# A change to a kernel

A Trainium2 kernel in raw Bass. Each change is traced through the code before it is run; then its result is given, and at the end why.

## The inputs

From the reference program:

~~~python
D_MODEL = 1024
BATCH = 1
SEQ = 512
DEPTH = 1
MIX_WIDTH = D_MODEL
SGU_WIDTH = MIX_WIDTH // 2
SGU_HEADS = 4
SGU_HEAD_DIM = SGU_WIDTH // SGU_HEADS
SGU_CHUNK = 128
RET_WIDTH = MIX_WIDTH - SGU_WIDTH
RET_HEADS = 4
RET_HEAD_DIM = RET_WIDTH // RET_HEADS
RET_CHUNK = 128
ROPE_BASE = 10000.0
IN_WIDTH = 2 * SGU_WIDTH + 4 * RET_WIDTH
IN_SPLITS = (SGU_WIDTH, 2 * SGU_WIDTH, 2 * SGU_WIDTH + RET_WIDTH,
             2 * SGU_WIDTH + 2 * RET_WIDTH, 2 * SGU_WIDTH + 3 * RET_WIDTH)
PEER_HEADS = 8
PEER_N_KEYS = 128
PEER_N_EXPERTS = PEER_N_KEYS * PEER_N_KEYS
PEER_TOPK = 16
PEER_QUERY_DIM = 256
PEER_KEY_DIM = PEER_QUERY_DIM // 2
PEER_TOKEN_BLOCK = 128
LN_EPS = 1e-5
GN_EPS = 1e-5
DEEPNORM_ALPHA = (2.0 * DEPTH) ** 0.25
DEEPNORM_BETA = (8.0 * DEPTH) ** -0.25
kernel_name = "hybrid_sgu_retention_peer_deepnorm"
_drawn_inputs = setup_inputs
def setup_inputs(seed: int = 0) -> dict:
    key = jax.random.key(seed)
    ks = jax.random.split(key, 20)
    f32 = jnp.float32
    nrm = lambda k, shape, scale: jax.random.normal(k, shape, f32) * scale
    base_decay = jnp.asarray(np.log(2.0 ** (5.0 + np.arange(RET_HEADS)) - 1.0), f32)
    return {
        "x": jax.random.normal(ks[0], (BATCH, SEQ, D_MODEL), f32),
        "w_in": nrm(ks[1], (DEPTH, D_MODEL, IN_WIDTH), D_MODEL ** -0.5),
        "sgu_ln_w": 1.0 + nrm(ks[2], (DEPTH, SGU_WIDTH), 0.02),
        "sgu_ln_b": nrm(ks[3], (DEPTH, SGU_WIDTH), 0.02),
        "sgu_w_s": nrm(ks[4], (DEPTH, SGU_HEADS, SGU_CHUNK, SGU_CHUNK), SGU_CHUNK ** -0.5),
        "sgu_b": 1.0 + nrm(ks[5], (DEPTH, SGU_HEADS, SGU_CHUNK), 0.02),
        "ret_decay_fwd": base_decay[None] + nrm(ks[6], (DEPTH, RET_HEADS), 0.05),
        "ret_decay_bwd": base_decay[None] + nrm(ks[7], (DEPTH, RET_HEADS), 0.05),
        "ret_gn_w": 1.0 + nrm(ks[8], (DEPTH, RET_WIDTH), 0.02),
        "w_out": nrm(ks[9], (DEPTH, MIX_WIDTH, D_MODEL), DEEPNORM_BETA * MIX_WIDTH ** -0.5),
        "ln1_w": 1.0 + nrm(ks[10], (DEPTH, D_MODEL), 0.02),
        "ln1_b": nrm(ks[11], (DEPTH, D_MODEL), 0.02),
        "peer_w_q": nrm(ks[12], (DEPTH, D_MODEL, PEER_HEADS * PEER_QUERY_DIM), D_MODEL ** -0.5),
        "peer_sub_keys": nrm(ks[13], (DEPTH, PEER_HEADS, 2, PEER_N_KEYS, PEER_KEY_DIM), PEER_KEY_DIM ** -0.5),
        "peer_u": nrm(ks[14], (DEPTH, PEER_N_EXPERTS, D_MODEL), D_MODEL ** -0.5),
        "peer_v": nrm(ks[15], (DEPTH, PEER_N_EXPERTS, D_MODEL), DEEPNORM_BETA),
        "ln2_w": 1.0 + nrm(ks[16], (DEPTH, D_MODEL), 0.02),
        "ln2_b": nrm(ks[17], (DEPTH, D_MODEL), 0.02),
    }
def setup_inputs(seed=0):
    import zlib
    import numpy as np
    out = dict(_drawn_inputs(seed))
    spreads = {}
    factors = {'sgu_ln_w': 3.209,
     'sgu_ln_b': 3.275,
     'sgu_b': 3.139,
     'ret_gn_w': 3.358,
     'ln2_w': 2.855,
     'ln2_b': 2.874}
    for name, (base, spread) in spreads.items():
        noise = np.random.default_rng([zlib.crc32(name.encode()), seed]).standard_normal(out[name].shape)
        drawn = base * np.exp(spread * noise) if base else spread * noise
        out[name] = __import__('jax').numpy.asarray(drawn.astype(out[name].dtype))
    for name, factor in factors.items():
        out[name] = (out[name] * factor).astype(out[name].dtype)
    return out
~~~

## The kernel

This version passes the check below. Parts that the changes do not touch are left out, as marked.

~~~python
import numpy as np
import concourse.bass as bass
from concourse import mybir
from contextlib import ExitStack
P = 128
SEQ, D = 512, 1024
NT = SEQ // P
KC = D // P
GW = 512
HEADS = 4
PH, TOPK, NK = 8, 16, 128
RING = 6
TILE0 = 4
ZSTAT_ROW = 272
GATHERED = 2
GUNITS = GATHERED * PH
DENSE = (NT - GATHERED) * P
HALF = NK // 2
DPAIRS = 4
FILL = list(range(16, HALF)) + list(range(16))
ROWS = GUNITS * TOPK
GROUPS = DENSE // 8
LAG = 2 * TOPK
EARLY = 4
EARLY_STEP = 16 * EARLY // GROUPS
LATE = HALF // 2 - EARLY
ROUND_ROW = 84
FIRST_ROWS = 9
CHOICES_ROW = 24
LATER_CHOICES = {ROUND_ROW + 1: 7, ROUND_ROW + 6: 8, ROUND_ROW + 12: 9, ROUND_ROW + 18: 10, ROUND_ROW + 24: 11, ROUND_ROW + 90: 12}
QUARTER = HALF // 2
TEAMS = DENSE // 16
SPREAD = ((1, 0), (1, 1))
def team_rows(r, s):
    first = {(0, 1): ROUND_ROW + 1, (1, 0): ROUND_ROW + 31, (1, 1): ROUND_ROW + 61}[r, s]
    return [first + m * 15 // 8 for m in range(TEAMS)]
def teams_after(n):
    return [(r, s, m) for r, s in SPREAD for m, row in enumerate(team_rows(r, s)) if row == n]
def products_after(n):
    return [k for k in range(HALF // 2) if n == team_rows(1, 1)[0] + (k + 2) * 15 // 8]
def sequence(r, n):
    if n < HALF:
        return n if r == 0 else HALF + n - 2 * LATE if n >= 2 * LATE else 2 * HALF + 2 * EARLY + n
    return 2 * HALF * r + n + (2 * EARLY if r == 0 else 0)
SEQUENCE = sorted((sequence(r, n), r, n) for r in range(2) for n in range(0, 2 * HALF, 2))
def chosen_before(n):
    units = [LATER_CHOICES[n]] if n in LATER_CHOICES else []
    if n % TOPK == 2 and n // TOPK + 2 < GUNITS and n // TOPK + 2 not in LATER_CHOICES.values():
        units.append(n // TOPK + 2)
    if n >= CHOICES_ROW and (n - CHOICES_ROW) % 2 == 0 and (n - CHOICES_ROW) // 2 < DENSE // P * PH:
        units.append(GUNITS + (n - CHOICES_ROW) // 2)
    return units
BATCH = 4
WIDE = 4
PAIRS = WIDE * TOPK + (TOPK - WIDE) * WIDE
HEAD_ORDER = list(range(TILE0, PH)) + list(range(TILE0))
ALPHA = 2.0 ** 0.25
EPS = 1e-5
SCALE = float(P) ** -0.5
STRIP = 2 * SEQ - P
NEG = -3.0e38
PIECES = 2
GATE_SCALE = 2.0 ** 14
GV, GU, GQ, GK, GRV, GG = range(6)
GROUP_COL = {GV: 512, GU: 0, GQ: 1024, GK: 1536, GRV: 2048, GG: 2560}
WRING = 4
WPART = 4
def static_jobs():
    jobs = []
    def add(kind, *arg, by):
        jobs.append((kind, arg, by))
    def split(g, *parts):
        for c in parts:
            jobs.append(("split", (g, c), None))
    def transposed(t):
        add("xT", t, 0, by="dve")
        add("xT", t, 1, by="dve")
# ... lines 78 to 109 left out
    def score(h):
        for m in range(NT):
            add("score", h, m, by="dve")
# ... lines 113 to 124 left out
    add("read", 3, by="dve")
    jobs.append(("norm", (3,), None))
    add("outA", 0, 0, by="dve")
    add("outA", 0, 1, by="dve")
    for h in range(HEADS):
        add("rT", h, by="act")
    front = len(jobs)
    for kind, *arg in (("out", 0, 0), ("out", 0, 1), ("outA", 1, 0), ("hT", 0, 0), ("hT", 0, 1),
                       ("query0", 0), ("keys0", 0), ("query0", 1), ("keys0", 1), ("outA", 1, 1),
                       ("out", 1, 0), ("out", 1, 1), ("out", 2, 0), ("out", 2, 1), ("query0", 2), ("keys0", 2),
                       ("out", 3, 0), ("dnorm", 2), ("out", 3, 1), ("query0", 3), ("keys0", 3),
                       ("hT", 1, 0), ("hT", 1, 1), ("hT", 2, 0), ("hT", 2, 1), ("dnorm", 3), ("hT", 3, 0),
                       ("hT", 3, 1)):
        if kind == "dnorm":
            jobs.append((kind, tuple(arg), None))
            continue
        add(kind, *arg, by="dve" if kind == "outA" or kind == "out" and arg[0] < GATHERED else "act")
    for t in range(GATHERED):
        jobs.append(("scale", (t,), None))
    for n in range(PH):
        if n == 4:
            jobs.append(("gelu", (0,), None))
        add("query", n, 0, by="act")
        if n:
            add("keys", n - 1, 0, by="act")
        add("query", n, 1, by="act")
        if n:
            add("keys", n - 1, 1, by="act")
    add("keys", PH - 1, 0, by="act")
    add("keys", PH - 1, 1, by="act")
    during = {(0, 2): 1, (0, 12): 2, (0, 26): 3, (1, 4): 8, (1, 11): 9, (1, 20): 10}
    def dense_first_half(r):
        for n in range(LATE if r == 1 else HALF // 2):
            if r == 1 and n < TEAMS:
                add("team", 1, 1, n, by="act")
                if n + 1 < TEAMS:
                    jobs.append(("onehot", (1, n + 1), None))
            add("act", r, n, by="act" if r == 0 else "dve")
            if (r, n) in during:
                jobs.append(("gelu", (during[r, n],), None))
            if (r, n) == (0, 21):
                jobs.append(("gates", (), None))
            if (r, n) == (0, 29):
                add("selT", 0, by="act")
                add("selT", 1, by="act")
    def gate_round():
        waiting = []
        for n in range(GROUPS):
            jobs.append(("half", (n,), None))
            while waiting and waiting[0] <= EARLY_STEP * (n - 1):
                add("act", 1, LATE + waiting.pop(0) // 16 - 1, by="dve")
            add("gate", n, by="dve")
            jobs.append(("early", (n,), None))
            if EARLY_STEP * (n + 1) // 16 > EARLY_STEP * n // 16:
                waiting.append(EARLY_STEP * (n + 1) // 16 * 16)
        for done in waiting:
            add("act", 1, LATE + done // 16 - 1, by="dve")
    def dense_second_half(r, units):
        for u in units:
            jobs.append(("gelu", (u,), None))
        if r == 0:
            jobs.append(("onehot", (0, 0), None))
        for n in range(HALF):
            if r == 0 and n >= QUARTER + 1 and (n - QUARTER) % 2:
                m = (n - QUARTER) // 2
                add("team", 1, 0, m, by="act")
                jobs.append(("onehot", divmod(m + 1, TEAMS), None))
                if m in between:
                    jobs.append(("gelu", (between[m],), None))
            jobs.append(("expert", (r, n), None))
    between = {1: 6, 9: 7}
    dense_first_half(0)
    gate_round()
    dense_second_half(0, range(4, 6))
    dense_first_half(1)
    dense_second_half(1, range(11, GUNITS))
    placed, used, n_front, n_score, n_late = [], [0] * 8, 0, 0, 0
    scoring = late = False
    for i, (kind, arg, by) in enumerate(jobs):
        if kind in ("split", "norm", "scale", "gelu", "gates", "expert", "onehot", "half", "early", "dnorm"):
            placed.append((kind, arg, by, None, None))
            continue
        if kind == "out" and arg[0] < 2:
            b, n = next((b, n) for k, a, _, b, n in placed if k == "outA" and a == arg)
            placed.append((kind, arg, by, b, n))
            continue
        scoring = scoring or kind == "score"
        b = n_front % 8
# ... lines 213 to 231 left out
def layer(nc, x, w_in, sgu_ln_w, sgu_ln_b, sgu_w_s, sgu_b, decay_fwd, decay_bwd, gn_w, w_out, ln1_w, ln1_b,
# ... lines 233 to 238 left out
    ALU, ACT = mybir.AluOpType, mybir.ActivationFunctionType
    AX = mybir.AxisListType
    JOBS, USED, FRONT = static_jobs()
    BANK = {(kind,) + arg: (b, n) for kind, arg, _, b, n in JOBS}
    TEAM = [("team",) + rs + (m,) for rs in SPREAD for m in range(TEAMS)]
    TEAM0 = {rs: k * TEAMS for k, rs in enumerate(SPREAD)}
    ctx = ExitStack()
    with ctx:
        def sb(name, shape, dt=f32):
            return ctx.enter_context(nc.sbuf_tensor(name, shape, dt))
        def sem(name):
            return ctx.enter_context(nc.semaphore(name))
        def parts(name, shape):
            with nc.sbuf_tensor(name, shape, f32r) as view:
                return view
# ... lines 254 to 258 left out
        vrow = [rows[:, 8 + s, :] for s in range(RING)]
# ... lines 260 to 263 left out
        def w_lo(g):
            return wparts[:, 2 * (g % 2), :, :]
        def w_hi(g):
            return wparts[:, 2 * (g % 2) + 1, :, :]
        def w_full(g):
            return wring[:, 2 * (g % 2), :, :]
# ... lines 270 to 274 left out
        S = pool_mem[:, 0:8192]
# ... lines 276 to 279 left out
        X = pool_mem[:, 4096:20480].rearrange("p (i n) -> p i n", i=HALF)
# ... lines 281 to 293 left out
        acc_rows = [y[:, t * D:(t + 1) * D] for t in range(GATHERED)]
# ... lines 295 to 305 left out
        lookd = wr[:, :].bitcast(bf16)
        ohi = sb("ohi", [P, 2, 2, PIECES, HALF, 4], f16)
        grid = sb("grid", [P, NK, 4], f16)
        table = sb("table", [P, TOPK, TOPK], bf16)
# ... lines 310 to 315 left out
        eqi = [work[:, 256 * k:256 * k + 256].bitcast(f16).rearrange("p (q n t) -> p q n t", q=2, t=4)
               for k in range(2)]
        ident = sb("ident", [P, P])
        zstat = sb("zstat", [P, 5, 2])
        zsum, zmean, zvar, zscale, zshift = (zstat[:, k, :] for k in range(5))
        zsq = [pool_mem[:, 4096 + a * D:4096 + (a + 1) * D] for a in range(2)]
        iota = sb("iota", [P, NK])
        dec = sb("dec", [P, 10, 2 * HEADS])
        ln_cols = dec[:, 0:2, :]
        dense_sum, dense_sq = (dec[:, 2 + k, 0:4].rearrange("p (a c) -> p a c", a=2) for k in range(2))
        dense_part, dense_mean, dense_var, dense_r, dense_shift = (dec[:, 4 + k, 0:2] for k in range(5))
        st = sb("st", [P, 8, 6])
        mv = sb("mv", [P, 8, 2])
# ... lines 329 to 335 left out
        pick = sb("pick", [P, 2, TOPK])
        best = sb("best", [P, GUNITS, TOPK])
        idx = sb("idx", [P, GUNITS, TOPK], i32)
        negmax = sb("negmax", [P, GUNITS])
        esum = sb("esum", [P, GUNITS])
        rsum = sb("rsum", [P, GUNITS])
        dots = sb("dots", [P, 4, TOPK])
        wgt = sb("wgt", [P, 2, TOPK])
# ... lines 344 to 352 left out
        ps = ctx.enter_context(nc.psum_tensor("ps", [P, 8, 512], f32))
        acc = [ps[:, 2 * k:2 * k + 2, :].rearrange("p a n -> p (a n)") for k in range(2)]
        full = [sem(f"bank_full{b}") for b in range(8)]
        free = [sem(f"bank_free{b}") for b in range(8)]
# ... lines 357 to 382 left out
        s_qh0, s_sc0 = sem("query0_ready"), sem("key_scores0_ready")
        s_best, s_exp = sem("best_ready"), sem("exp_ready")
        s_idx = sem("indices_ready")
        s_u = [sem(f"urow_gathered{s}") for s in range(RING)]
        s_v = [sem(f"vrow_gathered{s}") for s in range(RING)]
        s_dot, s_gel, s_vadd = sem("dots_done"), sem("gelu_ready"), sem("vrows_added")
        s_blk = [sem(f"blocks_loaded{s}") for s in range(DPAIRS)]
        s_vblkd = sem("v_block_used")
        s_chosen, s_off, s_dexp = sem("dense_chosen"), sem("offsets_ready"), sem("dense_exp_ready")
        s_gates, s_selT = sem("gates_ready"), sem("selT_ready")
        s_oh, s_ohl = sem("onehots_ready"), sem("last_eight_onehots_ready")
        s_ohq = sem("last_four_onehots_ready")
        s_act, s_wgtd = sem("dense_gelu_ready"), sem("dense_weights_ready")
        s_gx, s_gl = sem("gate_matrix_ready"), sem("dense_gelu_in_psum")
        s_early, s_earlyd = sem("early_gelu_ready"), sem("early_products_ready")
        s_vdone = sem("experts_added")
        s_alpha, s_zvar, s_zstat = sem("alpha_identity_ready"), sem("dense_variance_ready"), sem("dense_scale_ready")
        s_zn, s_zout = sem("dense_normalised"), sem("dense_output_ready")
        s_ln2, s_out = sem("output_ready"), sem("output_stored")
# ... lines 402 to 406 left out
        def w_low(engine, g, c):
            ks = slice(c * KC // WPART, (c + 1) * KC // WPART)
            return engine.tensor_tensor(w_lo(g)[:, ks, :], w_full(g)[:, ks, :], w_hi(g)[:, ks, :].bitcast(f32),
                                        ALU.subtract)
        block = ctx.enter_context(nc.Block())
        @block.sync
        def _(sp):
            def load_group(g, parts=range(WPART)):
                if g >= 2:
                    sp.wait_ge(s_wdone, g - 1)
                c0, n = GROUP_COL[g], KC // WPART
                for c in parts:
                    sp.dma_start(w_full(g)[:, c * n:(c + 1) * n, :], w_in3[:, c * n:(c + 1) * n, c0:c0 + GW]
                                 ).then_inc(s_w[g % 2][c], 16)
            def load_x(t):
                sp.dma_start(xh[:, t * D:(t + 1) * D], x[0, t * P:(t + 1) * P, :]).then_inc(s_x[t], 16)
# ... lines 423 to 455 left out
            def load_pair(p):
                _, r, n = SEQUENCE[p]
                if p == 0:
                    sp.wait_ge(s_sc0, TILE0)
                elif p == 2:
                    sp.wait_ge(s_wdone, 8)
                elif p == 3:
                    sp.wait_ge(s_wqd, TILE0 + PH)
                elif p >= DPAIRS:
                    _, r0, n0 = SEQUENCE[p - DPAIRS]
                    if n0 >= HALF:
                        sp.wait_ge(s_vblkd, r0 * HALF + n0 - HALF + 2)
                    else:
                        bank, used_ = BANK["act", r0, n0 // 2]
                        sp.wait_ge(full[bank], used_ + 1)
                if n < HALF:
                    src = u_pairs[(r * HALF + (FILL[n] if r == 0 else n)) // 2]
                else:
                    src = v_pairs[(r * HALF + n - HALF) // 2]
                sp.dma_start(dring[p % DPAIRS], src).then_inc(s_blk[p % DPAIRS], 16)
            for p in range(HALF + EARLY):
                load_pair(p)
            sp.wait_ge(s_best, PH)
            sp.dma_start(lnp2[:, 0, :], ln2_w[0].partition_broadcast(P)).then_inc(s_ln, 16)
            sp.dma_start(lnp2[:, 1, :], ln2_b[0].partition_broadcast(P)).then_inc(s_ln, 16)
            for p in range(HALF + EARLY, 2 * HALF):
                load_pair(p)
            for t in range(GATHERED, NT):
                for half in range(2):
                    sp.wait_ge(s_zout, 2 * (t - GATHERED) + half + 1)
                    c = half * 512
                    sp.dma_start(out3[:, t, c:c + 512], xh[:, t * D + c:t * D + c + 512]).then_inc(s_out, 16)
            sp.wait_ge(s_out, 32 * NT)
        @block.gpsimd
        def _(pool):
            nc.gpsimd.memset(ident[:], 0.0).then_inc(s_const, 1)
            nc.gpsimd.iota(iota[:], pattern=[[1, NK]], base=0, channel_multiplier=0,
                           allow_small_or_imprecise_dtypes=True).then_inc(s_const, 1)
            pool.wait_ge(s_const, 2)
            nc.gpsimd.affine_select(out=ident[:], in_=ident[:], compare_op=ALU.not_equal, fill=1.0, base=0,
                                    pattern=[[-1, P]], channel_multiplier=1).then_inc(s_const, 1)
            for g in range(GU, GG + 1):
                for c in range(WPART):
                    pool.wait_ge(s_whi, WPART * g + c + 1)
                    w_low(nc.gpsimd, g, c).then_inc(s_wlo, 1)
                if g == GK:
                    pool.wait_ge(s_mix, HEADS)
                    nc.gpsimd.iota(ahead, pattern=[[1, STRIP]], base=-(SEQ - P), channel_multiplier=-1,
                                   allow_small_or_imprecise_dtypes=True).then_inc(s_const, 1)
            pool.wait_ge(s_gain, 64)
            for t in range(NT):
                pool.wait_ge(s_gate, t + 1)
                nc.gpsimd.tensor_tensor(gate[:, t, :], gate[:, t, :], gains[:, 2, :], ALU.mult).then_inc(s_gg, 1)
            pool.wait_ge(s_gg, NT)
            for h in range(HEADS):
                pool.wait_ge(s_norm, h + 1)
                o = rnorm[:, h, :].rearrange("p (c n) -> p c n", c=NT)
                nc.gpsimd.tensor_tensor(o, o, gate[:, :, h * P:(h + 1) * P], ALU.mult).then_inc(s_rn, 1)
            pool.wait_ge(s_rT, HEADS)
            def gather_u(n):
                u, e = divmod(n, TOPK)
                if e == 0:
                    pool.wait_ge(s_idx, u + 1)
                if n >= RING:
                    pool.wait_ge(s_dot, n - RING + 1)
                nc.gpsimd.indirect_dma_start(urow[n % RING], None, peer_u2,
                                             bass.IndirectOffsetOnAxis(ap=idx[:, u, e:e + 1], axis=0)
                                             ).then_inc(s_u[n % RING], 16)
            def gather_v(n):
                u, e = divmod(n, TOPK)
                if n == 0:
                    pool.wait_ge(s_wdone, 8)
                if n >= RING:
                    pool.wait_ge(s_vadd, n - RING + 1)
                nc.gpsimd.indirect_dma_start(vrow[n % RING], None, peer_v2,
                                             bass.IndirectOffsetOnAxis(ap=idx[:, u, e:e + 1], axis=0)
                                             ).then_inc(s_v[n % RING], 16)
            for n in range(ROWS + LAG):
                if n < ROWS:
                    gather_u(n)
                if n >= LAG:
                    gather_v(n - LAG)
        @block.scalar
        def _(act):
            A = nc.scalar
            def copy(dst, src):
                return A.activation(dst, src, ACT.Copy)
            def exps(u):
                act.wait_ge(s_best, u + 1)
                A.activation(best[:, u, :], best[:, u, :], ACT.Exp, bias=negmax[:, u:u + 1],
                             accum_out=esum[:, u:u + 1]).then_inc(s_exp, 1)
            act.wait_ge(s_const, 3)
            A.activation(alpha_ident, ident[:], ACT.Copy, scale=ALPHA).then_inc(s_alpha, 1)
            A.activation(dots[:, 0, 0:1], ident[:, 0:1], ACT.Gelu)
            for kind, arg, by, b, n in JOBS:
                if kind == "scale":
                    t = arg[0]
                    act.wait_ge(s_h, 2 * t + 2)
                    A.activation(acc_rows[t], xh[:, t * D:(t + 1) * D], ACT.Copy, scale=ALPHA).then_inc(s_y, 1)
                    continue
                if kind in ("early", "expert"):
                    continue
                if kind == "dnorm":
                    a = arg[0] - GATHERED
                    act.wait_ge(s_hstat, a + 1)
                    for half in range(2):
                        z = xh[:, arg[0] * D + half * 512:arg[0] * D + half * 512 + 512]
                        A.activation(z, z, ACT.Identity, scale=dense_r[:, a:a + 1], bias=dense_shift[:, a:a + 1])
                        A.drain().then_inc(s_hz, 1)
                    continue
                if kind == "half":
                    n_ = arg[0]
# ... lines 568 to 574 left out
                    A.drain()
                    A.activation(four, four, ACT.Relu, bias=1.0, scale=-1.0).then_inc(s_ohq, 1)
                    continue
                if kind == "onehot":
# ... lines 579 to 616 left out
                elif kind == "gu":
                    A.activation(mixT[:, arg[0], :], bank, ACT.Gelu).then_inc(free[b], 1)
                    A.drain().then_inc(s_gu, 1)
                    if arg[0] == 3:
                        act.wait_ge(s_adec, 1)
                        A.activation(dec[:, 3, :], dec[:, 2, :], ACT.Exp, scale=-1.0).then_inc(s_edec, 1)
                elif kind == "qkT":
                    w, t = arg
# ... lines 625 to 689 left out
                elif kind == "act" and arg[0] == 0:
                    n_ = arg[1]
                    i = FILL[2 * n_]
                    if i == 0:
                        act.wait_ge(s_chosen, 2 * PH)
                    if i == 48:
                        act.wait_ge(s_h, 2 * GATHERED)
# ... lines 697 to 705 left out
                elif kind == "team":
                    _, s, m = arg
                    if m == 0:
                        act.wait_ge(s_vblkd, QUARTER * (s + 1))
                    A.activation(X[:, QUARTER * s:QUARTER * (s + 1), 16 * m:16 * m + 16],
                                 bank.rearrange("p (t i) -> p i t", t=16), ACT.Copy,
                                 scale=1.0 / GATE_SCALE).then_inc(free[b], 1)
                    if m == TEAMS - 1:
                        A.drain().then_inc(s_gx, 1)
# ... lines 715 to 737 left out
            for t in range(GATHERED):
                for half in range(2):
                    act.wait_ge(s_ln2, 2 * t + half + 1)
                    c = half * 512
                    act.dma_start(out3[:, t, c:c + 512], acc_rows[t][:, c:c + 512]).then_inc(s_out, 16)
        @block.vector
        def _(dve):
            V = nc.vector
# ... lines 746 to 909 left out
            def residual(t, half):
                b, n = BANK["out", t, half]
                if half == 0:
                    dve.wait_ge(s_x[t], 32)
                dve.wait_ge(full[b], n + 1)
                z = xh[:, t * D + half * 512:t * D + half * 512 + 512]
                V.scalar_tensor_tensor(z, z, ALPHA, ps[:, b, :], ALU.mult, ALU.add).then_inc(free[b], 1)
            def first_norm(t, known=0):
                fence()
                layer_norm(xh[:, t * D:(t + 1) * D], lnp[:, 0, :], lnp[:, 1, :], s_h, known).then_inc(s_h, 1)
            def dense_norm(t):
                a = t - GATHERED
                var = dense_var[:, a:a + 1]
                dve.wait_ge(s_hvar, a + 1)
                V.tensor_tensor(var, dense_sq[:, a, 0:1], dense_sq[:, a, 1:2], ALU.add)
                fence()
                V.tensor_scalar(var, var, 1.0 / D, None, ALU.mult)
                r = rstd(var, 1)
                V.tensor_copy(dense_r[:, a:a + 1], r)
                V.tensor_tensor(dense_shift[:, a:a + 1], dense_mean[:, a:a + 1], r, ALU.mult)
                fence().then_inc(s_hstat, 1)
            def top16(src, values, index, spare):
                V.max(values[:, 0:8], src)
                fence()
                V.max_index(index[:, 0:8], values[:, 0:8], src)
                V.match_replace(spare, values[:, 0:8], src, NEG)
                fence()
                V.max(values[:, 8:16], spare)
                fence()
                V.max_index(index[:, 8:16], values[:, 8:16], spare)
# ... lines 940 to 954 left out
            def positions():
                p = posb[:, 0, :, :]
                V.tensor_scalar(posab[:, 0, 0, :], pos[:, BATCH, :], 4, None, ALU.logical_shift_right)
                V.tensor_scalar(posab[:, 0, 1, :], pos[:, BATCH, :], 15, None, ALU.bitwise_and)
                fence()
                V.tensor_copy(p, posab[:, 0])
# ... lines 961 to 994 left out
            def choose_gathered(u):
# ... lines 996 to 1000 left out
                else:
                    dve.wait_ge(s_sc, 2 * PH)
                choose(S4[:, t, 2 * h:2 * h + 2, :], best[:, u, :], BATCH, False)
                positions()
# ... lines 1005 to 1008 left out
            def choose_dense(n):
                i, a = divmod(n, 2)
                h = HEAD_ORDER[i]
                dve.wait_ge(s_sc, 2 * i + 2)
                choose(S4[:, GATHERED + a, 2 * h:2 * h + 2, :], gated[:, a * PH + h, :], n % BATCH, True)
                fence().then_inc(s_chosen, 1)
                if n % BATCH == BATCH - 1:
                    pruned_positions()
                    look_up(slice(0, BATCH), lookd,
                            lambda s: sel[:, s % 2, :, HEAD_ORDER[(n - BATCH + 1 + s) // 2], :])
            def dense_offsets():
                V.tensor_copy(dsum[:], gated[:, :, 0])
                fence()
                V.tensor_tensor(gated[:], gated[:], dsum[:].unsqueeze(2).broadcast_to([P, 2 * PH, TOPK]),
                                ALU.subtract).then_inc(s_off, 1)
            def dense_gates():
                dve.wait_ge(s_dexp, 1)
                V.tensor_reduce(dsum[:], gated[:], AX.X, ALU.add)
                fence()
                V.tensor_scalar(dsum[:], dsum[:], 1.0 / GATE_SCALE, None, ALU.mult)
                fence()
                V.reciprocal(dsum[:], dsum[:])
                fence()
                V.tensor_tensor(gated[:], gated[:], dsum[:].unsqueeze(2).broadcast_to([P, 2 * PH, TOPK]),
                                ALU.mult).then_inc(s_gates, 1)
            def product_row(n):
                u, e = divmod(n, TOPK)
                dve.wait_ge(s_u[n % RING], 16 * (1 + n // RING))
                V.tensor_tensor_reduce(out=urow[n % RING], in0=urow[n % RING],
                                       in1=xh[:, u // PH * D:(u // PH + 1) * D], scale=1.0, scalar=0.0,
                                       op0=ALU.mult, op1=ALU.add, accum_out=dots[:, u % 4, e:e + 1]).then_inc(s_dot, 1)
            def weights(u):
                dve.wait_ge(s_exp, u + 1)
                V.reciprocal(rsum[:, u:u + 1], esum[:, u:u + 1])
                fence()
                dve.wait_ge(s_gel, u + 1)
                V.scalar_tensor_tensor(wgt[:, u % 2, :], dots[:, u % 4, :], rsum[:, u:u + 1], best[:, u, :],
                                       ALU.mult, ALU.mult)
                fence()
            def add_row(n):
                u, e = divmod(n, TOPK)
                t = u // PH
                if n == 0:
                    dve.wait_ge(s_y, GATHERED)
                if e == 0:
                    weights(u)
                dve.wait_ge(s_v[n % RING], 16 * (1 + n // RING))
                V.scalar_tensor_tensor(acc_rows[t], vrow[n % RING], wgt[:, u % 2, e:e + 1], acc_rows[t],
                                       ALU.mult, ALU.add).then_inc(s_vadd, 1)
                fence()
            def both(part, width):
                return part.unsqueeze(1).broadcast_to([P, 2, width, 4])
            def spread(row, n, width):
                return selT[:, row, 8 * n:8 * n + 8].rearrange("p (q t) -> p q t", q=2).unsqueeze(2).broadcast_to(
                    [P, 2, width, 4])
            def first_key(n):
                V.tensor_tensor(eqi[n % 2], spread(0, n, HALF), both(grid[:, 0:HALF, :], HALF), ALU.is_equal)
            def gate_rows(n):
                if n + 1 < GROUPS:
                    first_key(n + 1)
                V.tensor_tensor(ohj[:, n % 2, 0:1], spread(1, n, NK)[:, 0:1], both(grid[:], NK)[:, 0:1], ALU.is_equal)
                V.tensor_tensor(ohi[:, n % 2].rearrange("p q c n t -> p q c (n t)"),
                                eqi[n % 2].rearrange("p q n t -> p q (n t)").unsqueeze(2).broadcast_to(
                                    [P, 2, PIECES, HALF * 4]),
                                pieces[:, 2 * n:2 * n + 2].rearrange("p q c t -> p (q c) t").unsqueeze(2).broadcast_to(
                                    [P, 2 * PIECES, HALF, 4]), ALU.mult)
                fence().then_inc(s_oh, 1)
            def team_rows_of(r, s, m):
                g = TEAM0[r, s] + m
                keys = grid[:, r * HALF + s * QUARTER:r * HALF + (s + 1) * QUARTER, :]
                V.tensor_tensor(eq16, selT[:, 0, 16 * m:16 * m + 16].rearrange("p (q t) -> p q t", q=4).unsqueeze(
                    2).broadcast_to([P, 4, QUARTER, 4]), keys.unsqueeze(1).broadcast_to([P, 4, QUARTER, 4]),
# ... lines 1081 to 1092 left out
            def gate_pieces():
                for c in range(PIECES):
                    piece = pieces[:, :, c, :]
                    whole, rest = (gateT[k % 2].rearrange("p (g t) -> p g t", t=4) for k in (c, c + 1))
                    V.tensor_copy(piece, whole)
                    if c < PIECES - 1:
                        fence()
                        V.tensor_tensor(rest, whole, piece, ALU.subtract)
                    fence()
            def dense_weights(n):
                b, used_ = BANK["gate", n]
                dve.wait_ge(full[b], used_ + 1)
                if n == 0:
                    dve.wait_ge(s_act, 1)
                x3 = X[:, :, 8 * n:8 * n + 8]
                V.scalar_tensor_tensor(x3, ps[:, b, :].rearrange("p (t i) -> p i t", t=8), 1.0 / GATE_SCALE, x3,
                                       ALU.mult, ALU.mult).then_inc(free[b], 1)
            def gated_gelu(n):
                b, _ = BANK["act", 1, n]
                if n % TEAMS == 0:
                    dve.wait_ge(s_gx, n // TEAMS + 1)
                x3 = X[:, 2 * n:2 * n + 2, :]
                if n >= LATE:
                    dve.wait_ge(s_early, n - LATE + 1)
                    V.tensor_tensor(x3, early_acts[n - LATE].rearrange("p (i n) -> p i n", i=2), x3, ALU.mult
                                    ).then_inc(s_earlyd, 1)
                    return
                dve.wait_ge(s_gl, n + 1)
                V.tensor_tensor(x3, ps[:, b, :].rearrange("p (i n) -> p i n", i=2), x3, ALU.mult).then_inc(free[b], 1)
            def dense_scale():
                dve.wait_ge(s_zvar, 1)
                V.tensor_scalar(zvar[:], zvar[:], 1.0 / D, None, ALU.mult)
                r = rstd(zvar[:], 2)
                V.tensor_copy(zscale[:], r)
                V.tensor_tensor(zshift[:], zmean[:], r, ALU.mult)
                fence().then_inc(s_zstat, 1)
            def dense_outputs():
                for k in range(4):
                    dve.wait_ge(s_zn, k + 1)
                    z = xh[:, (2 * GATHERED + k) * 512:(2 * GATHERED + k + 1) * 512]
                    c = slice(k % 2 * 512, (k % 2 + 1) * 512)
                    V.tensor_tensor(z, z, lnp2[:, 0, c], ALU.mult)
                    fence()
                    V.tensor_tensor(z, z, lnp2[:, 1, c], ALU.add).then_inc(s_zout, 1)
            def finish(z):
                return layer_norm(z, lnp2[:, 0, :], lnp2[:, 1, :], s_ln2)
# ... lines 1139 to 1155 left out
            for n in range(ROWS + LAG):
                for c in chosen_before(n) if n < ROWS else ():
                    if c < GUNITS:
                        choose_gathered(c)
                    else:
                        choose_dense(c - GUNITS)
                if n == 54:
                    dense_offsets()
                if n == 67:
                    dense_gates()
                if n == ROUND_ROW:
                    dve.wait_ge(s_selT, 2)
                    gate_pieces()
                    first_key(0)
                    fence()
# ... lines 1171 to 1176 left out
                for r, s, m in teams_after(n):
                    team_rows_of(r, s, m)
                for k in products_after(n):
                    gated_gelu(k)
                if FIRST_ROWS <= n < ROWS:
                    product_row(n)
                if n >= LAG:
                    add_row(n - LAG)
                if n == ZSTAT_ROW:
                    dense_scale()
                if n == PH * TOPK + LAG:
                    dve.wait_ge(s_ln, 64)
                    finish(acc_rows[0]).then_inc(s_ln2, 1)
                    fence()
            dense_outputs()
            finish(acc_rows[1]).then_inc(s_ln2, 1)
        @block.tensor
        def _(pe):
            T = nc.tensor
            def product(dst, lhs, rhs, n):
                for i in range(n):
                    last = T.matmul(dst, lhs(i), rhs(i), start=(i == 0), stop=(i == n - 1))
                return last
            def project(dst, g, first, x_of, w_of, x_left=True):
                xs, ws = (lambda k: x_of(xhi4, k), lambda k: x_of(xlo, k)), (w_hi(g), w_lo(g))
                for n, (xp, wp) in enumerate(((0, 0), (1, 0), (0, 1))):
                    for k in range(KC):
# ... lines 1204 to 1211 left out
                        a, b_ = xs[xp](k), w_of(ws[wp], k)
                        last = T.matmul(dst, *((a, b_) if x_left else (b_, a)),
                                        start=(n == 0 and k == 0), stop=(n == 2 and k == KC - 1))
                return last
            def project_tokens(dst, g, t):
                return project(dst, g, t == 0, lambda x_, k: x_[:, t, k, :], lambda w_, k: w_[:, k, :])
            def group(half):
                pe.wait_ge(s_wo[half], 16)
                return wring[:, 2 + half, :, :]
            xhi4 = xhi.rearrange("p k (t n) -> p t k n", t=NT)
            def bank_of(k):
                return ps[:, k, :].rearrange("p (c n) -> p c n", c=4)
            def block_of(r, n):
                pair, side = divmod(sequence(r, n), 2)
                pe.wait_ge(s_blk[pair % DPAIRS], 16 * (1 + pair // DPAIRS))
                return dring[pair % DPAIRS][:, side * D:(side + 1) * D]
            pe.wait_ge(s_const, 3)
            for kind, arg, by, b, n in JOBS:
                if kind in ("split", "norm", "scale", "gelu", "gates", "onehot", "half", "dnorm"):
                    continue
                if kind == "early":
                    for m in range(EARLY_STEP * arg[0], EARLY_STEP * (arg[0] + 1)):
                        n_, q, k = LATE + m // 16, m // 8 % 2, m % 8
                        b, n = BANK["act", 1, n_]
                        if q == 0 and k == 0:
                            pe.wait_ge(free[b], n)
                        cols = block_of(1, 2 * n_ + q).rearrange("p (k n) -> p k n", k=KC)
                        last = T.matmul(ps[:, b, q * DENSE:(q + 1) * DENSE], cols[:, k, :], hT[:, 1, k, :],
                                        start=(k == 0), stop=(k == KC - 1))
                        if q == 1 and k == KC - 1:
                            last.then_inc(full[b], 1)
                    continue
                if kind == "act" and arg[0] == 1 and arg[1] >= LATE:
                    continue
                if kind == "expert":
                    r, i = arg
                    if i == 0 and r == 0:
# ... lines 1249 to 1346 left out
                elif kind == "out":
                    t, half = arg
                    w = group(half)
                    for k in range(KC):
                        T.matmul(bank, mixT[:, k, t * P:(t + 1) * P], w[:, k, :], start=(k == 0), stop=False)
                    pe.wait_ge(s_alpha, 1)
                    pe.wait_ge(s_x[t], 32)
                    last = T.matmul(bank, alpha_ident, xh[:, t * D + half * 512:t * D + half * 512 + 512],
# ... lines 1355 to 1393 left out
                elif kind == "keys":
                    i_, p = arg
                    h = HEAD_ORDER[i_]
                    pe.wait_ge(s_qh, 2 * i_ + p + 1)
                    for t in range(0 if h >= TILE0 else 1, NT):
                        last = T.matmul(bank4[:, t, :], qh[:, i_ % 2, p, t * P:(t + 1) * P],
                                        keysT[:, 2 * h + p, :], start=True, stop=True)
# ... lines 1401 to 1403 left out
                        cols = block_of(r, 2 * n_ + q).rearrange("p (k n) -> p k n", k=KC)
                        last = product(bank[:, q * DENSE:(q + 1) * DENSE], lambda k: cols[:, k, :],
                                       lambda k: hT[:, 1, k, :], KC)
                elif kind == "selT":
                    a = arg[0]
                    if a == 0:
                        pe.wait_ge(s_alpha, 1)
                        for k in range(4):
                            pe.wait_ge(free[k], USED[k])
                            for i in range(4):
                                T.matmul(bank_of(k)[:, i, :],
                                         hT[:, 1, k % 2 * 4 + i, k // 2 * P:(k // 2 + 1) * P], alpha_ident,
                                         start=(i == 0), stop=False)
                    pe.wait_ge(s_gates, 1)
                    T.transpose(bank4[:, 0, :], sel[:, a, 0].rearrange("p h k -> p (h k)"), ident[:])
                    T.transpose(bank4[:, 1, :], sel[:, a, 1].rearrange("p h k -> p (h k)"), ident[:])
                    last = T.transpose(bank4[:, 2, :], gated[:, a * PH:(a + 1) * PH, :].rearrange("p h k -> p (h k)"),
                                       ident[:])
                elif kind == "gate":
                    n_ = arg[0]
# ... lines 1424 to 1444 left out
                last.then_inc(full[b], 1)
                if kind == "query0" or (kind == "query" and arg[1] == 1):
                    T.drain().then_inc(s_wqd, 1)
                if used:
# ... lines 1449 to 1454 left out
_INS = ["x", "w_in", "sgu_ln_w", "sgu_ln_b", "sgu_w_s", "sgu_b", "ret_decay_fwd", "ret_decay_bwd", "ret_gn_w",
        "w_out", "ln1_w", "ln1_b", "peer_w_q", "peer_sub_keys", "peer_u", "peer_v", "ln2_w", "ln2_b"]
def kernel(**inputs):
    import numpy as _np
    import concourse.bacc as _bacc
    from concourse import mybir as _mybir
    from concourse.bass_utils import run_bass_kernel_spmd as _run
    nc = _bacc.Bacc("TRN2", target_bir_lowering=False, num_devices=1, dynamic_dma_scratch_size=8192)
    arrays, args = {}, []
    for name in _INS:
        a = _np.ascontiguousarray(inputs[name])
        arrays[f"in_{name}_dram"] = a
        args.append(nc.dram_tensor(f"in_{name}_dram", a.shape, _mybir.dt.from_np(a.dtype), kind="ExternalInput").ap())
    half = P // 2
# ... lines 1469 to 1473 left out
    args.append(nc.dram_tensor("rope_dram", table.shape, _mybir.dt.float32, kind="ExternalInput").ap())
    columns = _np.stack([inputs[name][0].reshape(KC, P).T for name in ("ln1_w", "ln1_b")], axis=1)
    arrays["ln1_columns_dram"] = _np.ascontiguousarray(columns)
    args.append(nc.dram_tensor("ln1_columns_dram", columns.shape, _mybir.dt.float32, kind="ExternalInput").ap())
    blocks = _np.ascontiguousarray(inputs["peer_u"][0].reshape(NK, NK, KC, P).transpose(0, 3, 2, 1))
    pairs = (blocks, inputs["peer_v"][0].reshape(NK, NK, D))
    for name, table in zip(("u_pairs_dram", "v_pairs_dram"), pairs):
        table = _np.ascontiguousarray(table.reshape(HALF, 2, P, D).transpose(0, 2, 1, 3).reshape(HALF, P, 2 * D))
        arrays[name] = table
        args.append(nc.dram_tensor(name, table.shape, _mybir.dt.float32, kind="ExternalInput").ap())
    out = nc.dram_tensor("out_dram", (1, SEQ, D), _mybir.dt.float32, kind="ExternalOutput").ap()
# ... lines 1485 to 1488 left out
~~~

## The check

Each version is built for the chip and then run in the instruction-level simulator with its race detector on. The run must end, and the outputs must be finite and agree with the reference within bounds. A version can fail by a data race, a semaphore race, a deadlock, NaN or inf, wrong values, a read of memory that it has not written, or a refusal by the build. The simulator fills memory that was never written with NaN and refuses most reads of bytes that still belong to an earlier tile.

## Change 1, to the kernel above

~~~diff
--- before.py
+++ after.py
@@ -24,10 +24,14 @@
 EARLY = 4
 EARLY_STEP = 16 * EARLY // GROUPS
 LATE = HALF // 2 - EARLY
-ROUND_ROW = 84
+ROUND_ROW = 112
+PE_ROWS = 32
+QUERY_ROWS = 10
+PAIR_ROWS = 3
+PE_ROWS_ADDED = 76
 FIRST_ROWS = 9
 CHOICES_ROW = 24
-LATER_CHOICES = {ROUND_ROW + 1: 7, ROUND_ROW + 6: 8, ROUND_ROW + 12: 9, ROUND_ROW + 18: 10, ROUND_ROW + 24: 11, ROUND_ROW + 90: 12}
+LATER_CHOICES = {72: 7, 113: 8, 119: 9, 125: 10, 131: 11, 174: 12}
 QUARTER = HALF // 2
 TEAMS = DENSE // 16
 SPREAD = ((1, 0), (1, 1))
@@ -141,28 +145,39 @@
         add(kind, *arg, by="dve" if kind == "outA" or kind == "out" and arg[0] < GATHERED else "act")
     for t in range(GATHERED):
         jobs.append(("scale", (t,), None))
+    def with_rows(rows_, kind, *arg):
+        mine = [m for m in rows_ if 0 <= m < PE_ROWS]
+        for m in mine:
+            jobs.append(("diag", (m,), None))
+        add(kind, *arg, by="act")
+        for m in mine:
+            jobs.append(("vrow", (m,), None))
     for n in range(PH):
         if n == 4:
             jobs.append(("gelu", (0,), None))
-        add("query", n, 0, by="act")
+        with_rows(range(2 * n - QUERY_ROWS, 2 * n - QUERY_ROWS + 1), "query", n, 0)
         if n:
             add("keys", n - 1, 0, by="act")
-        add("query", n, 1, by="act")
+        with_rows(range(2 * n - QUERY_ROWS + 1, 2 * n - QUERY_ROWS + 2), "query", n, 1)
         if n:
             add("keys", n - 1, 1, by="act")
     add("keys", PH - 1, 0, by="act")
     add("keys", PH - 1, 1, by="act")
-    during = {(0, 2): 1, (0, 12): 2, (0, 26): 3, (1, 4): 8, (1, 11): 9, (1, 20): 10}
+    during = {(0, 0): 1, (0, 6): 2, (0, 13): 3, (0, 22): 4, (1, 4): 10, (1, 12): 11, (1, 22): 12}
     def dense_first_half(r):
         for n in range(LATE if r == 1 else HALF // 2):
             if r == 1 and n < TEAMS:
                 add("team", 1, 1, n, by="act")
                 if n + 1 < TEAMS:
                     jobs.append(("onehot", (1, n + 1), None))
-            add("act", r, n, by="act" if r == 0 else "dve")
+            if r == 0:
+                m = 2 * PH - QUERY_ROWS + PAIR_ROWS * n
+                with_rows(range(m, m + PAIR_ROWS), "act", 0, n)
+            else:
+                add("act", r, n, by="dve")
             if (r, n) in during:
                 jobs.append(("gelu", (during[r, n],), None))
-            if (r, n) == (0, 21):
+            if (r, n) == (0, 15):
                 jobs.append(("gates", (), None))
             if (r, n) == (0, 29):
                 add("selT", 0, by="act")
@@ -185,6 +200,9 @@
         if r == 0:
             jobs.append(("onehot", (0, 0), None))
         for n in range(HALF):
+            if r == 0 and n == QUARTER:
+                for u in range(7, 8):
+                    jobs.append(("gelu", (u,), None))
             if r == 0 and n >= QUARTER + 1 and (n - QUARTER) % 2:
                 m = (n - QUARTER) // 2
                 add("team", 1, 0, m, by="act")
@@ -192,16 +210,17 @@
                 if m in between:
                     jobs.append(("gelu", (between[m],), None))
             jobs.append(("expert", (r, n), None))
-    between = {1: 6, 9: 7}
+    between = {4: 8, 12: 9}
     dense_first_half(0)
     gate_round()
-    dense_second_half(0, range(4, 6))
+    dense_second_half(0, range(5, 7))
     dense_first_half(1)
-    dense_second_half(1, range(11, GUNITS))
+    dense_second_half(1, range(13, GUNITS))
     placed, used, n_front, n_score, n_late = [], [0] * 8, 0, 0, 0
     scoring = late = False
     for i, (kind, arg, by) in enumerate(jobs):
-        if kind in ("split", "norm", "scale", "gelu", "gates", "expert", "onehot", "half", "early", "dnorm"):
+        if kind in ("split", "norm", "scale", "gelu", "gates", "expert", "onehot", "half", "early", "dnorm", "diag",
+                    "vrow"):
             placed.append((kind, arg, by, None, None))
             continue
         if kind == "out" and arg[0] < 2:
@@ -319,6 +338,7 @@
         zstat = sb("zstat", [P, 5, 2])
         zsum, zmean, zvar, zscale, zshift = (zstat[:, k, :] for k in range(5))
         zsq = [pool_mem[:, 4096 + a * D:4096 + (a + 1) * D] for a in range(2)]
+        diag = sb("diag", [P, 4, P])
         iota = sb("iota", [P, NK])
         dec = sb("dec", [P, 10, 2 * HEADS])
         ln_cols = dec[:, 0:2, :]
@@ -386,6 +406,8 @@
         s_u = [sem(f"urow_gathered{s}") for s in range(RING)]
         s_v = [sem(f"vrow_gathered{s}") for s in range(RING)]
         s_dot, s_gel, s_vadd = sem("dots_done"), sem("gelu_ready"), sem("vrows_added")
+        s_wgt, s_diag = sem("row_weights_ready"), sem("weight_diagonal_ready")
+        s_pv, s_pvd = sem("vrow_in_psum"), sem("psum_rows_added")
         s_blk = [sem(f"blocks_loaded{s}") for s in range(DPAIRS)]
         s_vblkd = sem("v_block_used")
         s_chosen, s_off, s_dexp = sem("dense_chosen"), sem("offsets_ready"), sem("dense_exp_ready")
@@ -525,8 +547,10 @@
                 u, e = divmod(n, TOPK)
                 if n == 0:
                     pool.wait_ge(s_wdone, 8)
-                if n >= RING:
-                    pool.wait_ge(s_vadd, n - RING + 1)
+                if RING <= n < PE_ROWS + RING:
+                    pool.wait_ge(s_pv, n - RING + 1)
+                elif n >= RING:
+                    pool.wait_ge(s_vadd, n - RING + 1 - PE_ROWS)
                 nc.gpsimd.indirect_dma_start(vrow[n % RING], None, peer_v2,
                                              bass.IndirectOffsetOnAxis(ap=idx[:, u, e:e + 1], axis=0)
                                              ).then_inc(s_v[n % RING], 16)
@@ -554,6 +578,15 @@
                     A.activation(acc_rows[t], xh[:, t * D:(t + 1) * D], ACT.Copy, scale=ALPHA).then_inc(s_y, 1)
                     continue
                 if kind in ("early", "expert"):
+                    continue
+                if kind == "diag":
+                    m = arg[0]
+                    u, i = divmod(m, TOPK)
+                    act.wait_ge(s_wgt, u + 1)
+                    if m >= 4:
+                        act.wait_ge(s_pv, m - 3)
+                    A.activation(diag[:, m % 4, :], ident[:], ACT.Copy, scale=wgt[:, u % 2, i:i + 1]
+                                 ).then_inc(s_diag, 1)
                     continue
                 if kind == "dnorm":
                     a = arg[0] - GATHERED
@@ -1038,6 +1071,8 @@
                                        in1=xh[:, u // PH * D:(u // PH + 1) * D], scale=1.0, scalar=0.0,
                                        op0=ALU.mult, op1=ALU.add, accum_out=dots[:, u % 4, e:e + 1]).then_inc(s_dot, 1)
             def weights(u):
+                if 2 <= u < PE_ROWS // TOPK + 2:
+                    dve.wait_ge(s_diag, TOPK * (u - 1))
                 dve.wait_ge(s_exp, u + 1)
                 V.reciprocal(rsum[:, u:u + 1], esum[:, u:u + 1])
                 fence()
@@ -1048,7 +1083,7 @@
             def add_row(n):
                 u, e = divmod(n, TOPK)
                 t = u // PH
-                if n == 0:
+                if n == PE_ROWS:
                     dve.wait_ge(s_y, GATHERED)
                 if e == 0:
                     weights(u)
@@ -1056,6 +1091,10 @@
                 V.scalar_tensor_tensor(acc_rows[t], vrow[n % RING], wgt[:, u % 2, e:e + 1], acc_rows[t],
                                        ALU.mult, ALU.add).then_inc(s_vadd, 1)
                 fence()
+            def add_psum_rows():
+                dve.wait_ge(s_pv, PE_ROWS)
+                V.tensor_tensor(acc_rows[0], acc[0], acc_rows[0], ALU.add)
+                fence().then_inc(s_pvd, 1)
             def both(part, width):
                 return part.unsqueeze(1).broadcast_to([P, 2, width, 4])
             def spread(row, n, width):
@@ -1161,7 +1200,7 @@
                         choose_dense(c - GUNITS)
                 if n == 54:
                     dense_offsets()
-                if n == 67:
+                if n == 73:
                     dense_gates()
                 if n == ROUND_ROW:
                     dve.wait_ge(s_selT, 2)
@@ -1180,8 +1219,13 @@
                     gated_gelu(k)
                 if FIRST_ROWS <= n < ROWS:
                     product_row(n)
-                if n >= LAG:
+                if LAG <= n < LAG + PE_ROWS and n % TOPK == 0:
+                    weights((n - LAG) // TOPK)
+                    fence().then_inc(s_wgt, 1)
+                if n >= LAG + PE_ROWS:
                     add_row(n - LAG)
+                if n == PE_ROWS_ADDED:
+                    add_psum_rows()
                 if n == ZSTAT_ROW:
                     dense_scale()
                 if n == PH * TOPK + LAG:
@@ -1227,7 +1271,20 @@
                 return dring[pair % DPAIRS][:, side * D:(side + 1) * D]
             pe.wait_ge(s_const, 3)
             for kind, arg, by, b, n in JOBS:
-                if kind in ("split", "norm", "scale", "gelu", "gates", "onehot", "half", "dnorm"):
+                if kind in ("split", "norm", "scale", "gelu", "gates", "onehot", "half", "dnorm", "diag"):
+                    continue
+                if kind == "vrow":
+                    m = arg[0]
+                    if m == 0:
+                        for k in range(2):
+                            pe.wait_ge(free[k], USED[k])
+                    pe.wait_ge(s_diag, m + 1)
+                    pe.wait_ge(s_v[m % RING], 16 * (1 + m // RING))
+                    for half in range(2):
+                        last = T.matmul(ps[:, half, :], diag[:, m % 4, :],
+                                        vrow[m % RING][:, half * 512:(half + 1) * 512], start=(m == 0),
+                                        stop=(m == PE_ROWS - 1))
+                    last.then_inc(s_pv, 1)
                     continue
                 if kind == "early":
                     for m in range(EARLY_STEP * arg[0], EARLY_STEP * (arg[0] + 1)):
@@ -1407,7 +1464,7 @@
                 elif kind == "selT":
                     a = arg[0]
                     if a == 0:
-                        pe.wait_ge(s_alpha, 1)
+                        pe.wait_ge(s_pvd, 1)
                         for k in range(4):
                             pe.wait_ge(free[k], USED[k])
                             for i in range(4):
@@ -1459,7 +1516,7 @@
     import concourse.bacc as _bacc
     from concourse import mybir as _mybir
     from concourse.bass_utils import run_bass_kernel_spmd as _run
-    nc = _bacc.Bacc("TRN2", target_bir_lowering=False, num_devices=1, dynamic_dma_scratch_size=8192)
+    nc = _bacc.Bacc("TRN2", target_bir_lowering=False, num_devices=1, dynamic_dma_scratch_size=4096)
     arrays, args = {}, []
     for name in _INS:
         a = _np.ascontiguousarray(inputs[name])
~~~

### Trace

1. The hunks in order.
   - Constants: `ROUND_ROW` 84→112, new `PE_ROWS=32` and companions, `LATER_CHOICES` renumbered.
   - Jobs: `with_rows` wraps the queries and the r=0 `act` jobs with `diag` and `vrow` jobs; the gelu jobs move.
   - SBUF: new `diag` [P,4,P].
   - Semaphores: `s_wgt`, `s_diag`, `s_pv`, `s_pvd`.
   - Pool: `gather_v` waits on `s_pv`, then on a shifted `s_vadd`.
   - ACT: builds diagonals from `wgt`.
   - DVE: weights without adds for units 0–1, `add_psum_rows` at row 76, `dense_gates` at 73.
   - PE: `vrow` matmuls into banks 0–1; `selT` waits `s_pvd` in place of `s_alpha`.
   - Build: DMA scratch 8192→4096.

2. Row coverage. `range(2 * n - QUERY_ROWS, ... + 1)` with n=5,6,7 gives m=0,2,4; the second form gives 1,3,5; negative m is filtered. `act` n=0 starts at 16-10=6: rows 6,7,8. n=1 gives 9–11, n=3 gives 15–17, n=8 gives 30,31 (32 filtered). Each of the 32 rows appears once, in order.

3. Can the `diag` ring be overwritten early? Slot m%4, with `act.wait_ge(s_pv, m - 3)` for m≥4. For m=4 that is s_pv≥1, row 0's second matmul complete; for m=31, s_pv≥28, so row 27 in the same slot is consumed. The Trainium skill's tensor-engine page says matmuls complete in program order, so the increment on the second covers the first. PE waits `s_diag >= m+1` before reading. Closed both ways.

4. Is the `vrow` ring safe across the changeover? `gather_v(6)` waits s_pv≥1; `gather_v(37)` waits s_pv≥32, row 31 in slot 1. `gather_v(38)` waits s_vadd≥38-6+1-32=1, the first add, which is row 32 in slot 2; 38%6=2. The last, n=255, waits 218, which is row 249. `s_v[m % RING]` values are unchanged. No gap at the boundary.

5. Is `wgt` overwritten while ACT reads it? `weights(0)` runs at DVE row 32, `weights(1)` at 48; each is followed by a fence carrying `s_wgt`. `weights(2)`, through `add_row(32)` at row 64, reuses slot 0 after `s_diag>=16`; `weights(3)` at row 80 waits 32. From u=4 only DVE reads. Closed by `dve.wait_ge(s_diag, TOPK * (u - 1))`.

6. Deadlock, early rows. Diag 0 sits before ACT's work for query(5,0) and needs DVE row 32. Row 32 runs `choose_dense(4)`, i=2, s_sc≥6, met by the keys jobs up to i_=2, placed before query 5. It also needs gelu 0, placed at n=4, which wants early dots. `product_row(32)` needs `gather_u(32)`, before the first `gather_v`. Diag 16 sits in act(0,3) and needs DVE row 48. Row 48 needs `choose_dense(12)`, i=6, s_sc≥14, earlier on ACT. Its product needs `gather_u(48)`, behind `gather_v(15)`, s_pv≥10, row 9 in act(0,1). Gelu 1 sits after act(0,0). No cycle.

7. Rows 64–112. `weights(2)` needs gelu 2, after act(0,6), with dots up to row 47. `gather_u(70)` needs s_pv≥32, met in act(0,8). `dense_gates` at 73 needs the exp in the `gates` job at (0,15), after `dense_offsets` at 54; gelu 3 at (0,13) wants dots to 63. Gelu 4 at (0,22) wants dots to row 79 and serves `weights(4)` at row 96. Row 76 waits s_pv≥32, already met. `selT` at (0,29) follows row 76; row 112 waits for selT. Consistent.

8. After the round. At row 112 dots through 111 exist, so gelu 5 and gelu 6 (dots to 95 and 111) can run after the round, and `weights(5)` follows the round in row 112. Gelu 7 wants row 127 and serves row 144; team (1,0) starts at row 143. Gelu 8, after team 4 (row 150) and the one-hot for team 5 (152), serves row 160. Gelu 9, after team 12 (row 165), serves 176. Gelu 10, after team (1,1,4) at row 180, serves 192; gelu 11 after team 12 at 195 serves 208. Gelu 12 at (1,22) serves 224, where products up to k=25 come first; the `s_gl` of k=23 to 25 comes after gelu 12, which wants only dots to 207. Gelu 13–15 follow and serve 240–272. All meet.

9. Choices. Unit 7 at row 72, units 8–11 at 113–131, 12 at 174, 13 at 178, 14 at 194, 15 at 210; 2–6 keep 2,18,34,50,66. Each precedes its first product row 16u by more than the ring depth. Every unit appears once. The score area for gathered tiles should lie below column 4096 of `pool_mem`, where X starts, but the definition of `S4` is not printed.

10. Banks 0–1. PE waits `free[k] >= USED[k]` at m=0, which is placed inside query(5,0). If a later job before row 0's release still used bank 0 or 1, that wait could not be met, or the group would be overwritten. Bank assignment lies in the left-out tail of `static_jobs`; the printed lines neither confirm nor refute it. On the release side `selT` waits `s_pvd`, incremented after the DVE read. `start=(m == 0)` clears each bank once, and the interleaved matmuls use other banks if that assignment holds.

11. `add_psum_rows` adds PSUM to SBUF, one PSUM input, legal. `acc_rows[0]` is initialised: `add_row(32)` at row 64 waits s_y≥2 first, since n==PE_ROWS is now the first add. Rows 0–31 belong to units 0–1, tile 0. Fences separate `add_row(44)` from it. The dropped `s_alpha` wait is covered by the same wait in PE's earlier `out` jobs.

12. ACT's treatment of `vrow`: the printed skip names only `("early", "expert")`. With by=None and b=None, `vrow` reaches left-out lines before the `elif` chain. Some jobs by "dve" must also be turned away there, but whether the test admits None is not printed. This stays open.

13. Space: `diag` adds 2048 bytes per partition while the scratch falls by 4096, if it is counted per partition, so room grows. The gather ring shrinks; each gather moves 128 rows, and nothing printed shows it to be too small. Operands of ACT (`scale` as [P,1]) and PE (512 columns, one bank) are legal.

14. Weighing: every printed handshake closes. The riskiest new access is the long accumulation in banks 0–1, bounded by `free[k] >= USED[k]` and `s_pvd`. What remains is left-out code: bank assignment and ACT's fall-through. A pass is expected.

Verdict before the run: it passes the check (chance of passing: 71 in 100).

### Result

The version deadlocked.

~~~text
DeadlockException: Deadlock detected!
simulate(): machine quiescent with 51 timeline(s) still parked — deadlock:
  core 0 I-11387: parked on SemWait { wait: SyncWait { sync_type: semaphore, id: 209, ant_name: Some("onehots_ready"), wait_mode: sem_ge_imm, wait_value: Some(43), wait_reg: None }, receive_overhead_ns: 29 }
  core 0 I
~~~

## Trying a fix

The printed wait wants `onehots_ready` at 43; the rest is cut. Counting one increment per gate group (32), then likely one per team, 43 is team (1,0,10), whose row is 143 + 150//8 = 161. At row 160 the DVE first calls `finish(acc_rows[0])` after `dve.wait_ge(s_ln, 64)`. SP issues the `lnp2` loads after pair 67, which waits for `s_vblkd` 8·7 = 56, that is `expert` (0,55). That job follows teams 10 and 11 on PE, so the cycle closes. `ROUND_ROW = 112` set it off: with 84, team (1,0,15) fell in row 143. The loads need a place whose pair waits finish before row 160. Ending the first loop at pair 63 asks only for 48 experts, behind team 7 of row 156, and leaves the rows alone.

~~~diff
--- before.py
+++ after.py
@@ -496,10 +496,10 @@
                     src = v_pairs[(r * HALF + n - HALF) // 2]
                 sp.dma_start(dring[p % DPAIRS], src).then_inc(s_blk[p % DPAIRS], 16)
-            for p in range(HALF + EARLY):
+            for p in range(HALF):
                 load_pair(p)
             sp.wait_ge(s_best, PH)
             sp.dma_start(lnp2[:, 0, :], ln2_w[0].partition_broadcast(P)).then_inc(s_ln, 16)
             sp.dma_start(lnp2[:, 1, :], ln2_b[0].partition_broadcast(P)).then_inc(s_ln, 16)
-            for p in range(HALF + EARLY, 2 * HALF):
+            for p in range(HALF, 2 * HALF):
                 load_pair(p)
             for t in range(GATHERED, NT):
~~~

Pair 63 waits for 48 experts, reachable with team rows up to 156, and `s_best` reaches 8 in row 72, so both `lnp2` loads can land before row 160. Every pair is still loaded once and in order. The risk is the memory under `lnp2`, whose definition is not printed: it is written eight experts sooner, though still behind `s_best`. Later rows, 161 to 272, show no further cycle in the printed waits, but they have not yet run. Chance of passing: 82 in 100.

The patched version passed the check.

The run confirms that the cycle is gone and that the earlier write to `lnp2` meets no race or wrong value in the check; the patched version was not run on a chip. The patch cures the fault and keeps all of the change; pairs 64 to 67 now stand behind the two loads. Several points rest on left-out lines: that `s_best` reaches 8 in row 72, that each team raises `s_oh` by one and its PE job waits for it, that `s_vblkd` rises by one per expert, and which other loads raise `s_ln` to 64. The printed wait and the pass of a patch that moves only the two loads agree with them. By the printed waits, placing the loads after pair 65, which waits for 52 experts behind team 9 of row 159, would also break the cycle; that version was not run.

## Why change 1 failed

Rule, read from the code: a queue issues in order, so a DMA behind a wait does not start until that wait is met. Before the change the last (1, 0) one-hot fell at row 143, ahead of the fixed row 160, so the loads' pair waits could be met in time. A chip would hang too: the Trainium skill's hang page lists unsatisfiable semaphore waits as a cause.

The trace in hindsight. Step 8 went wrong. It computed team rows up to 165 in the (1, 0) series, past row 160, checked the gelu jobs against them, and closed with "All meet." No step visited `dve.wait_ge(s_ln, 64)` or the sync queue that feeds it.

The trace followed the moved rows through the vector, scalar and tensor engines and the gathers, and left out the sync queue, whose `load_pair` waits depend on the same rows.

Step 14's "every printed handshake closes" is therefore false. The counts of steps 2, 3 and 4 hold. The bank and fall-through questions of steps 10 and 12 were left open; the patched version keeps those lines and passed.

To carry over. When a change shifts the rows at which one queue produces data, list every wait on that queue whose order against those rows changes. Trace what raises its semaphore, here a DMA, back through all earlier waits on the queue that issues it, to see whether they need rows after that wait.
